# A change to a kernel

A Trainium2 kernel in raw Bass. Each change is traced through the code before it is run; then its result is given, and at the end why.

## The inputs

From the reference program:

~~~python
D_MODEL = 1024
BATCH = 1
SEQ = 1024
DEPTH = 1
GLA_HEADS = 4
GLA_DK = 64
GLA_DV = 128
GLA_QK_WIDTH = GLA_HEADS * GLA_DK
GLA_WIDTH = GLA_HEADS * GLA_DV
GATE_RANK = 16
GATE_NORMALIZER = 16.0
CHUNK = 64
CONV_WIDTH = D_MODEL // 2
CONV_GROUPS = 8
CONV_K = 3
MIX_WIDTH = GLA_WIDTH + CONV_WIDTH
D_FF = int(math.ceil(8 * D_MODEL / 3 / 256) * 256)
NORM_EPS = 1e-6
COL_Q = GLA_QK_WIDTH
COL_K = GLA_QK_WIDTH
COL_V = GLA_WIDTH
COL_G = GLA_WIDTH
COL_A = GATE_RANK
COL_CB = CONV_WIDTH
COL_CC = CONV_WIDTH
COL_CH = CONV_WIDTH
IN_COLS = COL_Q + COL_K + COL_V + COL_G + COL_A + COL_CB + COL_CC + COL_CH
CHUNK_2 = 128
A_WIDTH = D_MODEL
A_GROUPS = 8
A_GROUP_DIM = A_WIDTH // A_GROUPS
N_HEADS = 16
HEAD_DIM = 64
B_WIDTH = N_HEADS * HEAD_DIM
DILATED_PATTERNS = ((128, 1), (512, 4), (2048, 16))
BLOCK = 128
N_BRANCHES = 2
EPS = 1e-6
NEG_INF = -1e30
IN_COLS_2 = 3 * A_WIDTH + 4 * B_WIDTH + N_BRANCHES * D_MODEL
_drawn_inputs = setup_inputs
def setup_inputs(seed=0):
    out = dict(first_inputs(seed))
    for name, value in second_inputs(seed + 1).items():
        if name != "x":
            out[name + "_2"] = value
    return out
def setup_inputs(seed=0):
    import zlib
    import numpy as np
    out = dict(_drawn_inputs(seed))
    spreads = {}
    factors = {'b_gate': 8.0,
     'gla_norm_g': 6.447,
     'norm2_g': 4.673,
     'norm_f_g': 2.711,
     'b_s_2': 8.289,
     'g_v_2': 24.472}
    for name, (base, spread) in spreads.items():
        noise = np.random.default_rng([zlib.crc32(name.encode()), seed]).standard_normal(out[name].shape)
        drawn = base * np.exp(spread * noise) if base else spread * noise
        out[name] = __import__('jax').numpy.asarray(drawn.astype(out[name].dtype))
    for name, factor in factors.items():
        out[name] = (out[name] * factor).astype(out[name].dtype)
    return out
~~~

## The kernel

This version passes the check below. Parts that the changes do not touch are left out, as marked.

~~~python
import concourse.bass as bass
from concourse import mybir
from contextlib import ExitStack
import numpy as np
P = 128
D = 1024
S = 1024
KT = D // P
HALF = 512
EPS = 1e-6
GLA_HEADS, DK, DV, CHUNK, RANK = 4, 64, 128, 64, 16
NCH = S // CHUNK
NBLK = S // P
D_FF = 2816
HEADS, DH = 16, 64
PAIRS = HEADS // 2
U_A = 0
U_Q, U_K, U_V, U_G = 1, 3, 5, 9
U_CONV = 13
# ... lines 20 to 24 left out
U_DOWN = U_DUO + 2 * DUOS
DOWN_TILES = (8, 8, 6)
U_W, V_DIRECT, V_DUOS = 101, 6, 17
V_DUO = U_W + V_DIRECT
U_ATT = V_DUO + 2 * V_DUOS
# ... lines 30 to 35 stand in the diff
    if U_GU <= c < U_DOWN:
        tile, up = (c - U_GU) // 2, (c - U_GU) % 2
        return 33 + 2 * tile + up + 8 * (tile // 8)
    if U_DOWN <= c < U_W:
        n, m = (c - U_DOWN) // 8, (c - U_DOWN) % 8
        return (49, 73, 93)[n] + m
    if U_W <= c < V_DUO:
        return W_QKV + c - U_W
    if V_DUO <= c < U_ATT:
        q, s = (c - V_DUO) // 2, (c - V_DUO) % 2
        if is_av(q):
            return W_AV + av_tile(q) + s
# ... lines 48 to 54 stand in the diff
    return q >= 13
def is_qkv(q):
    return not (is_av(q) or is_au(q))
def av_tile(q):
    return 2 * (q - 1)
# ... lines 60 to 67 left out
class Unit:
    def __init__(self, c, reg=None, a=0):
        self.c, self.reg, self.a = c, reg, a
    def plus(self, n):
        return Unit(self.c + n, self.reg, self.a)
    @property
    def slot(self):
        return self.c % 2
    def count(self, n=0):
        return self.c + n if self.reg is None else self.reg * self.a + (self.c + n)
    def turn(self, scale, n):
        k = scale * (self.c // 2 + n - (DUOS if self.c >= U_DOWN else 0) - (V_DUOS if self.c >= U_ATT else 0))
        return k if self.reg is None else self.reg * (scale * self.a // 2) + k
class Pair:
    def __init__(self, off, reg=None):
        self.off, self.reg = off, reg
    def count(self, per, k):
        k += per * self.off
        return k if self.reg is None else self.reg * per + k
    def unit(self, m):
        c = U_ATT + 4 * self.off + m
        return Unit(c) if self.reg is None else Unit(c, self.reg, 4)
    def index(self, per=1, k=0):
        return self.count(per, k)
# ... lines 92 to 105 left out
PE_STEPS = [x.split("/") for x in PE_STEPS]
# ... lines 107 to 114 left out
PE_REST = "t0 t1//o0 t2//o1 t3//o2 t4//o3 t5//o4 t6//o5 t7//o6//o7//".split("/")
REST = "X0 O p0 X1 p1 w z X2 p2 X3 p3 X4 p4 X5 p5 X6 p6 X7 p7"
def steps(text, before=True, done=True, head=True, first=True):
    for x in text.split():
# ... lines 119 to 121 left out
            yield kind, n
AT_Z = 3
AT_TURN = {6: (0, 1, 2, 3), 7: (4, 5, 6, 7), 8: (8, 9), 9: (10, 11)}
AT_KV = (10, 11)
AT_SCORES = (12, 17)
# ... lines 127 to 132 stand in the diff
def two_blocks(nc, xT, weights, vecs, gate_up, mix_w, mix_b, dist, logm, ident, out):
    f32, f32r = mybir.dt.float32, mybir.dt.float32r
    ALU = mybir.AluOpType
    ACT = mybir.ActivationFunctionType
    ctx = ExitStack()
    with ctx:
        at = {}
        top = (nc.sbuf_base + 63) // 64 * 64
        def place(name, cols, dt=f32, offset=None, rows=P):
            nonlocal top
            shape = [rows] + (list(cols) if isinstance(cols, (list, tuple)) else [cols])
            size = 4 * int(np.prod(shape[1:]))
            if offset is None:
# ... lines 146 to 148 left out
        XH = place("x_hi", [KT, S], f32r)
        XL = place("x_lo", [KT, S], f32r)
        WK = place("work", [20, S])
        XR = place("residual", [KT, S])
        wk, xr = at["work"], at["residual"]
        WR = place("w_raw", [2, KT, P])
        WH = place("w_hi", [2, KT, P], f32r)
        WL = place("w_lo", [2, KT, P], f32r)
        VEC = place("vectors", VECS)
        IDN = place("identity", P)
        ONES = place("ones", P)
        R = place("rstd", S)
        RT = place("rstd_tokens", [4, NBLK])
# ... lines 162 to 165 left out
        TMP = 16
# ... lines 167 to 169 left out
        VS = [place(f"gla_v_states{h}", [NCH, DV], f32, (xr, wk + U_V * 4096)[h // 2] + h % 2 * 8192)
              for h in range(GLA_HEADS)]
        KS = place("gla_k_s", [2, S], f32, xr + 4 * 4096)
# ... lines 173 to 194 left out
        AG = place("att_a_gate", S, f32, wk + 16 * 4096)
        SBG = place("att_b_gate", S, f32, wk + 17 * 4096)
        GAB = place("att_gates", [2, S], f32, wk + 18 * 4096)
# ... lines 198 to 209 left out
        R1 = WK[:, 19]
# ... lines 211 to 216 left out
        PD = psum("dense", [P, 2, S])
        PA = psum("aux", [P, 4, HALF])
        def dram(name, n):
            return nc.dram_tensor(name, (n, P, S), f32, kind="Internal").ap()
        d_x, d_qkv, d_mix = dram("kept_x", KT), dram("kept_qkv", 3 * KT), dram("kept_mixed", KT)
# ... lines 222 to 226 left out
        def sem(name):
            return ctx.enter_context(nc.semaphore(name))
        x_in = [sem(f"x_in{k}") for k in range(KT)]
        vec_in, tab_in, gat_in = sem("vec_in"), sem("tab_in"), [sem("gat_in0"), sem("gat_in1")]
        consts = sem("consts")
        w_raw = [sem("w_raw0"), sem("w_raw1")]
        w_hi, w_lo, mm_done, evac = sem("w_hi"), sem("w_lo"), sem("mm_done"), sem("evac")
# ... lines 234 to 240 stand in the diff
        s_t, m_t, mh, m_ready = sem("silu_done"), sem("m_t"), sem("mh"), sem("m_ready")
        z_mm, z_abs, z_add, ga, gd = sem("z_mm"), sem("z_abs"), sem("z_add"), sem("gla_act"), sem("gla_dve")
        g_tp, g_tc, kv_mm, st_c = sem("g_tp"), sem("g_tc"), sem("kv_mm"), sem("state_c")
        g_const, sc_mm, sc_cp, sc_sel, o_mm = sem("g_const"), sem("sc_mm"), sem("sc_cp"), sem("sc_sel"), sem("o_mm")
# ... lines 245 to 266 left out
        ld = [sem("ld0"), sem("ld1")]
        a_in = [sem(f"y_a_in{t}") for t in range(3)]
        m1 = sem("merged")
        fin, fin_pool, fin_act, outs = sem("fin"), sem("fin_pool"), sem("fin_act"), sem("outs")
        turns = sem("turns")
        def vec(c, n=1):
            return VEC[:, c:c + n]
        def one(t):
            return t.rearrange("p a n -> p (a n)")
        SQ_NORM2, SQ_F, SQ_V, SQ_END = 8, 16, 32, 40
        LD_GA, LD_GB, LD_X = 0, 16, 24
# ... lines 278 to 283 left out
        def half(p, i):
# ... lines 285 to 310 left out
        def bank(b):
# ... lines 312 to 326 left out
        def _(sp):
            def load(u):
                if u.c >= 2:
                    sp.wait_ge(w_lo, u.count(-1))
                sp.dma_start(WR[:, u.slot].rearrange("p k c -> p (k c)"),
                             weights[where(u.c) if u.reg is None else u.count()]).then_inc(w_raw[u.slot], 16)
# ... lines 333 to 386 left out
            for s in range(2):
                u = Unit(U_DOWN + s)
                sp.dma_start(WR[:, u.slot].rearrange("p k c -> p (k c)"), weights[where(u.c)]
                             ).then_inc(w_raw[u.slot], 16)
# ... lines 391 to 403 left out
            def load_mix(g):
                if g >= 2:
                    sp.wait_ge(mixed, g - 1)
                for r, src in enumerate((mix_w, mix_b)):
                    sp.dma_start(MIXES[:, g % 2, r], src[:, g * P:(g + 1) * P]).then_inc(gat_in[g % 2], 16)
# ... lines 409 to 415 left out
            def load_qk(j, h, first):
# ... lines 417 to 419 left out
                for t, sm, c in ((Q2, q_in, 0), (K2, k_in, 1)):
                    src = d_qkv[3 * j + c, h * DH:(h + 1) * DH, :]
                    sp.dma_start(t[0:DH], src).then_inc(sm, 16)
                    sp.dma_start(t[DH:P], src).then_inc(sm, 16)
# ... lines 424 to 442 left out
            for m in range(2):
                u = Unit(U_ATT + m)
                sp.dma_start(WR[:, u.slot].rearrange("p k c -> p (k c)"), weights[where(u.c)]
                             ).then_inc(w_raw[u.slot], 16)
# ... lines 447 to 455 left out
            with sp.Fori(0, PAIRS - 1) as j:
                load_qk(j, 1, False)
                load(Unit(U_ATT + 2, j, 4))
                load(Unit(U_ATT + 3, j, 4))
# ... lines 460 to 462 left out
                load(Unit(U_ATT + 4, j, 4))
                load(Unit(U_ATT + 5, j, 4))
            load_qk(PAIRS - 1, 1, False)
            for m in range(4):
                load(Unit(U_ATT + 4 * (PAIRS - 1) + 2 + m))
# ... lines 468 to 470 left out
            sp.wait_ge(vt_tp, 2 * PAIRS)
            for k in range(KT):
                if k >= 3:
                    sp.wait_ge(x_ready, 32 + k - 3 + 1)
# ... lines 475 to 486 stand in the diff
            for k in range(KT):
                fetch(d_ga[k], evac, U_PA + k + 1)
                if k == 0:
                    sp.wait_ge(sp_x, 16 * 2 * KT)
                fetch(d_yb[k], m_ready, 22 + k + 1)
                load(Unit(U_PA + k + 3))
            sp.wait_ge(sp_t[1], 16 * (12 + KT))
            for k in range(KT):
                load(Unit(U_PB + k + 3))
# ... lines 496 to 513 stand in the diff
            def split(u):
                pool.wait_ge(w_hi, u.count(1))
                for at4 in (slice(0, 4), slice(4, 8)):
                    last = pool.tensor_tensor(WL[:, u.slot, at4], WR[:, u.slot, at4],
                                              WH[:, u.slot, at4].bitcast(f32), ALU.subtract)
                last.then_inc(w_lo, 1)
            def splits(c, n):
                if n >= 2:
                    with pool.Fori(0, n // 2) as i:
                        split(Unit(c, i, 2))
                        split(Unit(c + 1, i, 2))
                if n % 2:
                    split(Unit(c + n - 1))
            pool.memset(ONES[:], 1.0).then_inc(consts, 1)
            for u in range(2, U_OUT + 2):
                split(Unit(u))
                if u == 3:
                    pool.wait_ge(rs, 1)
# ... lines 532 to 545 left out
            def lo_half(p, i):
                pool.wait_ge(*product(p, i, d_hi, w_hi))
                h = half(p, i)
                at4 = slice(4 * (h % 2), 4 * (h % 2) + 4)
                pool.tensor_tensor(WL[:, h // 2, at4], quarter(p, i), WH[:, h // 2, at4].bitcast(f32),
                                   ALU.subtract).then_inc(*((d_lo, 1) if i < 6 else (w_lo, 2)))
# ... lines 552 to 560 left out
            for q in range(V_DUOS):
                for i in range(7):
                    lo_half(DUOS + q, i)
                    if i == 2 and group(q) is not None:
                        mask(group(q))
            splits(U_ATT, 2)
            def stage(pair, m, before=None, done=None, head=True):
                if m == 1 and done:
                    gate_y(done[0])
                if before:
                    split(pair.unit(m).plus(1))
                if m == 1:
                    pool.wait_ge(gated, pair.count(2, 1))
                    pool.wait_ge(mx_in, pair.count(16, 16))
                    pool.tensor_tensor(MXL[:], MXL[:], AG[:], ALU.mult).then_inc(ya_up, 1)
            def gate_y(pair):
                pool.wait_ge(yh, pair.count(4, 4))
                pool.wait_ge(gated, pair.count(2, 2))
                pool.tensor_tensor(Y[:], Y[:], SBG[:], ALU.mult).then_inc(yb_up, 1)
# ... lines 580 to 591 stand in the diff
                pe.wait_ge(w_hi, u.count(1))
                pe.wait_ge(w_lo, u.count(1))
                if u.c >= 2 and not banks:
                    pe.wait_ge(evac, u.count(-1))
                order = [(t, k) for t in range(2) for k in range(nk)]
                if ready:
                    order = [(t, k) for k in range(nk) for t in range(2)]
                for g, (t, k) in enumerate(order):
                    dst = PD[:, u.slot, t * HALF:(t + 1) * HALF]
                    if ready and t == 0:
                        pe.wait_ge(ready[0], ready[1] + k + 1)
                    if banks and k == 0:
                        for there in banks[t]:
                            pe.wait_ge(*there)
                    tok = slice(t * HALF, (t + 1) * HALF)
                    hi, lo = (H[k][:, tok], L[k][:, tok]) if isinstance(H, list) else (H[:, k, tok], L[:, k, tok])
                    pe.matmul(dst, WH[:, u.slot, k], hi, start=(k == 0), stop=False)
                    pe.matmul(dst, WH[:, u.slot, k], lo, start=False, stop=False)
                    last = pe.matmul(dst, WL[:, u.slot, k], hi, start=False, stop=(k == nk - 1))
                    if t == 1 and k == nk - 1:
                        last.then_inc(mm_done, 1)
                    elif half is not None and k == nk - 1:
                        last.then_inc(half, 1)
                    if between:
                        between(g)
            def units(c, n, **kw):
                if n >= 2:
                    with pe.Fori(0, n // 2) as i:
                        unit(Unit(c, i, 2), **kw)
                        unit(Unit(c + 1, i, 2), **kw)
                if n % 2:
                    unit(Unit(c + n - 1), **kw)
            def token_sums(count, src, bank=0, blocks=range(NBLK)):
                pe.wait_ge(acc, count)
# ... lines 626 to 628 left out
                last.then_inc(ss, 1)
            def spread(n, diagonals, bank=0, halves=range(2)):
                pe.wait_ge(dg, n)
                for t in halves:
                    last = pe.matmul(PA[:, bank + t], ONES[:], diagonals[:, t * HALF:(t + 1) * HALF],
                                     start=True, stop=True)
                last.then_inc(spr, 1)
            def beside(**steps):
                return lambda g: [f() for f in steps.get(f"g{g}", ())]
# ... lines 638 to 640 left out
            def rank_part(k):
                if k == 0:
                    pe.wait_ge(w_lo, 1)
                pe.wait_ge(x_ready, k + 1)
                for t in range(2):
                    tok = slice(t * HALF, (t + 1) * HALF)
                    dst = PD[0:2 * RANK, 0, tok]
                    pe.matmul(dst, WH[:, 0, k, 0:2 * RANK], XH[:, k, tok], start=(k == 0), stop=False)
                    last = pe.matmul(dst, WH[:, 0, k, 0:2 * RANK], XL[:, k, tok], start=False, stop=(k == KT - 1))
                if k == KT - 1:
                    last.then_inc(mm_done, 1)
            def q_part(k):
                if k == 0:
                    pe.wait_ge(w_hi, 2)
                    pe.wait_ge(w_lo, 2)
                for t in range(2):
                    tok = slice(t * HALF, (t + 1) * HALF)
                    dst = PD[:, 1, tok]
# ... lines 659 to 661 left out
                if k == KT - 1:
                    last.then_inc(mm_done, 1)
# ... lines 664 to 668 left out
            def gate_logits():
                pe.wait_ge(tab_in, 48)
                pe.wait_ge(a_there, 1)
# ... lines 672 to 676 left out
            def turn(n):
                if n < 4:
                    src = KS[:, n // 2]
                    pe.wait_ge(gd, 11 + 2 * (n // 2))
                else:
                    src = WK[:, U_V + n // 2 - 2]
# ... lines 683 to 702 left out
            def scores(j):
# ... lines 704 to 709 left out
                for b in range(NBLK):
                    tok = slice(b * P, (b + 1) * P)
# ... lines 712 to 749 left out
            unit(Unit(U_GU), ready=(x_ready, 16),
                 between=beside(g8=[lambda: token_sums(16, WK[:, TMP + 2])],
# ... lines 752 to 808 left out
            for n, tiles in enumerate(DOWN_TILES):
                of = [kept(8 * n + k) for k in range(tiles)]
# ... lines 811 to 815 left out
            unit(Unit(U_W), ready=(x_ready, 24), between=beside(
                g8=[lambda: token_sums(31, WK[:, TMP + 2]), lambda: token_sums(32, WK[:, TMP + 3], 2)],
                g15=[lambda: spread(3, WK[:, 8]), lambda: spread(4, WK[:, TMP + 3], 2)]))
# ... lines 819 to 853 left out
            def score_chunk(pair, m, n):
                i, c, w = chunks_of(m)[n]
                base, sb = steps_before(m), m % 2
                bank = 0 if sb and n % 2 else 2
# ... lines 858 to 866 left out
                dst = PA[:, bank, 0:w]
# ... lines 868 to 870 left out
            def turn_p(pair, m, k):
                base, sb = steps_before(m), m % 2
                bank = k % 2 if sb else 1
# ... lines 874 to 883 left out
            def weigh_v(pair, m, k):
# ... lines 885 to 889 left out
                dst = PA[:, 3, lo:HALF]
# ... lines 891 to 893 left out
            def stage(pair, m, before=None, **have):
                def between(g):
                    for kind, n in steps(PE_STEPS[m % 2][g], before=bool(before), first=m == 0):
                        if kind == "s":
                            score_chunk(pair, m, n)
                        elif kind == "t":
                            turn_p(*before, n)
                        elif kind == "o":
                            weigh_v(*before, n)
                        else:
                            v_transposes(pair, n)
                banks = None
                if pair.reg is None and pair.off == 0 and m == 0:
                    banks = [(joined, 4 * (DUOS + V_DUOS))], [(evac, U_ATT), (b_lo, 9)]
                unit(pair.unit(m), between=between, banks=banks)
            all_stages(pe, stage)
            def rest(g):
                for kind, k in steps(PE_REST[g + 1]):
                    (turn_p if kind == "t" else weigh_v)(Pair(PAIRS - 1), 3, k)
            rest(-1)
            unit(Unit(U_PA), ready=(x_ready, 32), between=rest)
# ... lines 915 to 940 stand in the diff
                    act.wait_ge(mm_done, u.count(-1))
                act.copy(WH[:, u.slot], WR[:, u.slot]).then_inc(w_hi, 1)
            def splits(c, n):
                if n >= 2:
                    with act.Fori(0, n // 2) as i:
                        split(Unit(c, i, 2))
                        split(Unit(c + 1, i, 2))
                if n % 2:
                    split(Unit(c + n - 1))
            def square(src, n, scale=1.0):
                if n >= 2:
                    act.wait_ge(acc, n - 1)
                act.activation(WK[:, TMP + n % 2], src, ACT.Square, scale=scale).then_inc(sq, 1)
            def root(n, cols=slice(0, NBLK)):
                act.wait_ge(rr, n)
                act.activation(RT[:, n % 4, cols], RT[:, n % 4, cols], ACT.Sqrt).then_inc(rt, 1)
            def rstd(n, dst=R[:], bank=0):
                act.wait_ge(spr, n)
                act.copy(dst, one(PA[:, bank:bank + 2])).then_inc(rs, 1)
# ... lines 960 to 962 left out
            for k in range(KT):
                act.wait_ge(x_in[k], 16)
                act.activation(XH[:, k], XR[:, k], ACT.Copy, scale=vec(V_G1 + k)).then_inc(xh, 1)
                if k == 0:
                    act.wait_ge(w_raw[0], 16)
                    act.copy(WH[:, 0, :, 0:RANK], WR[:, 0, :, 0:RANK]).then_inc(w_hi, 1)
                if k == 1:
                    act.wait_ge(w_raw[1], 16)
                    act.copy(WH[:, 1], WR[:, 1]).then_inc(w_hi, 1)
# ... lines 972 to 975 left out
            for u in range(1, U_OUT):
# ... lines 977 to 1000 left out
                for n in AT_TURN.get(u, ()):
# ... lines 1002 to 1004 left out
                    src = PA[:, n % 4].rearrange("p (b f) -> p b f", f=P)
                    if i < 2:
                        act.copy(KTOK[:, blocks, i * P:(i + 1) * P], src).then_inc(g_tc, 1)
                    else:
                        of = VS[i - 2][:].rearrange("p (b e) d -> p e b d", e=2)
                        act.copy(of[rows_v(0), 0, blocks], src[rows_v(0)])
                        act.copy(of[rows_v(1), 1, blocks], src[rows_v(1)]).then_inc(g_tc, 1)
# ... lines 1012 to 1024 left out
                if u in AT_O:
                    h = AT_O.index(u)
                    act.wait_ge(o_mm, h + 1)
                    act.copy(MIXED[h], one(PA[:, 2:4])).then_inc(o_cp, 1)
# ... lines 1029 to 1031 left out
                    act.activation(GSQ, MIXED[h], ACT.Square).then_inc(o_sq, 1)
# ... lines 1033 to 1036 left out
                for k in AT_SPLIT.get(u, ()):
# ... lines 1038 to 1041 left out
                    act.copy(MIX_H[k], MIXED[k]).then_inc(xh, 1)
            def hi_part(k, src, scale=None):
                if scale is None:
                    act.copy(XH[:, k], src).then_inc(xh, 1)
                else:
                    act.activation(XH[:, k], src, ACT.Copy, scale=scale).then_inc(xh, 1)
# ... lines 1048 to 1066 left out
            def hi_again(e, t, p=0):
                act.wait_ge(mm_done, units_before(p))
                act.wait_ge(t_sum, 4 if p < DUOS else 8)
                tok = slice(t * HALF, (t + 1) * HALF)
# ... lines 1071 to 1266 left out
            for q in range(V_DUOS):
# ... lines 1268 to 1297 left out
                else:
                    u = Unit(U_ATT)
                    act.wait_ge(w_raw[u.slot], u.turn(16, 1))
                    act.wait_ge(prod, 6 * p + 5)
                    act.copy(WH[:, u.slot], WR[:, u.slot]).then_inc(w_hi, 1)
                    act.wait_ge(right_in, 16)
                    act.wait_ge(prod, 6 * p + 6)
                    act.copy(XHV[:, 0, :, HALF:S], RIGHT_IN[:]).then_inc(b_hi, 1)
# ... lines 1306 to 1315 left out
            def p_hi(pair, m, k):
                base, sb = steps_before(m), m % 2
                lo = max(0, k - 4 * sb) * P
                bank = k % 2 if sb else 1
# ... lines 1320 to 1322 left out
                act.copy(PH[:, k % 2, lo:HALF], PA[:, bank, lo:HALF]).then_inc(ph, 1)
            def o_part(pair, m):
                act.wait_ge(pv, pair.count(24, steps_before(m) + 4 + 4 * (m % 2)))
                act.copy(OT[0:DH], PA[DH:P, 3]).then_inc(o_half, 1)
            def gate(pair, m):
# ... lines 1328 to 1330 left out
                dst = (AG[:], SBG[:], GAB[:, 0], GAB[:, 1])[m]
                act.wait_ge(evac, u.count(1))
                act.activation(dst, WK[:, 12 + u.slot], ACT.Tanh, scale=0.5).then_inc(g_act, 1)
            def store(pair, m):
                if m == 0:
                    act.wait_ge(ya_up, pair.count(1, 1))
                    act.dma_start(d_ya[pair.index()], MXL[:]).then_inc(sp_ya, 16)
                elif m >= 2:
                    act.wait_ge(g_act, pair.count(4, m + 1))
                    act.dma_start((d_ga, d_gb)[m - 2][pair.index()], GAB[:, m - 2]).then_inc(sp_t[m - 2], 16)
            def store_y(pair):
                act.wait_ge(yb_up, pair.count(1, 1))
                act.dma_start(d_yb[pair.index()], Y[:]).then_inc(sp_x, 16)
            def stage(pair, m, before=None, done=None, head=True):
                if m == 1 and not done:
                    act.wait_ge(sp_mx[3], 32)
                for kind, n in steps(ACT_STEPS[m % 2], bool(before), bool(done), head, m < 2):
# ... lines 1348 to 1365 left out
                    elif kind == "v" and m == 1:
# ... lines 1367 to 1369 left out
                        act.copy(VHL[:, :, 4 * n:4 * n + 4, 0:DH].rearrange("p h b d -> p b h d"),
                                 PA[:, n].rearrange("p (b h d) -> p b h d", h=2, d=DH)).then_inc(v_hi, 1)
# ... lines 1372 to 1374 left out
            act.wait_ge(mm_done, U_PA)
            for kind, k in steps(REST):
# ... lines 1377 to 1380 left out
                elif kind == "w":
                    split(Unit(U_PA + 1))
# ... lines 1383 to 1385 left out
            o_part(final, 3)
            gate(final, 3)
            store(final, 3)
            split(Unit(U_PA + 2))
# ... lines 1390 to 1399 stand in the diff
                if k:
                    split(Unit(U_PA + k + 2))
                loaded(n)
                if k == 0:
                    for t in range(2):
                        act.wait_ge(sp_t[t], 16 * (12 + KT))
                    act.wait_ge(sp_x, 16 * 2 * KT)
                act.activation(MH[:, k], WK[:, TMP + n % 2], ACT.Copy, scale=0.5).then_inc(mh, 1)
            for k in range(KT):
# ... lines 1409 to 1433 stand in the diff
                dve.wait_ge(made, n)
                if scale is None:
                    dve.tensor_tensor(L[:, k], src, H[:, k].bitcast(f32), ALU.subtract).then_inc(ready, 1)
                else:
                    dve.scalar_tensor_tensor(L[:, k], src, scale, H[:, k].bitcast(f32),
                                             ALU.mult, ALU.subtract).then_inc(ready, 1)
            def add_square(n, first, dst, src=None):
                src = WK[:, TMP + n % 2] if src is None else src
                dve.wait_ge(sq, n + 1)
                if first:
                    dve.tensor_copy(dst, src).then_inc(acc, 1)
                else:
                    dve.wait_ge(acc, n)
                    dve.tensor_tensor(dst, dst, src, ALU.add).then_inc(acc, 1)
            def mean_recip(n, width=D, bank=0, cols=slice(0, NBLK)):
                dst = RT[:, n % 4, cols]
                dve.wait_ge(ss, n)
                chain(dve.tensor_scalar(dst, PA[:, bank, cols], 1.0 / width, EPS, ALU.mult, ALU.add))
                dve.reciprocal(dst, dst).then_inc(rr, 1)
            def diagonals(n, dst, blocks=range(NBLK)):
                dve.wait_ge(rt, n)
                b0, b1 = blocks[0], blocks[-1] + 1
                dve.tensor_tensor(dst[:, b0 * P:b1 * P].rearrange("p (b t) -> p b t", t=P),
                                  IDN[:].unsqueeze(1).to_broadcast([P, b1 - b0, P]),
                                  RT[:, n % 4, b0:b1].unsqueeze(2).to_broadcast([P, b1 - b0, P]),
                                  ALU.mult).then_inc(dg, 1)
            nonlocal_cv = [0]
            def chain(ins):
                nonlocal_cv[0] += 1
                ins.then_inc(cv, 1)
                dve.wait_ge(cv, nonlocal_cv[0])
            def scaled(u, dst):
                dve.wait_ge(mm_done, u.count(1))
                return dve.tensor_tensor(dst, PD[:, u.slot], R[:], ALU.mult).then_inc(evac, 1)
            dve.wait_ge(vec_in, 16)
            dve.wait_ge(w_hi, 1)
            dve.tensor_tensor(WH[:, 0, :, RANK:2 * RANK], WR[:, 0, :, 0:RANK], WH[:, 0, :, 0:RANK].bitcast(f32),
                              ALU.subtract).then_inc(w_lo, 1)
            for k in range(KT):
                lo_part(k, XR[:, k], k + 1, vec(V_G1 + k))
                if k == 1:
                    dve.wait_ge(w_hi, 2)
                    dve.tensor_tensor(WL[:, 1], WR[:, 1], WH[:, 1].bitcast(f32), ALU.subtract).then_inc(w_lo, 1)
            for k in range(KT):
                add_square(k, k == 0, WK[:, TMP + 2])
            def raw(u):
                dve.wait_ge(mm_done, u + 1)
                dve.tensor_copy(WK[:, u], PD[:, u]).then_inc(evac, 1)
            dve.wait_ge(mm_done, 1)
            dve.tensor_copy(WK[0:2 * RANK, 0], PD[0:2 * RANK, 0]).then_inc(evac, 1)
# ... lines 1484 to 1488 left out
            dve.wait_ge(rs, 1)
            for u, rows in ((0, slice(0, 2 * RANK)), (1, slice(0, P))):
                dve.tensor_tensor(WK[rows, u], WK[rows, u], R[rows], ALU.mult).then_inc(a_there, 1)
            def gla_gates(stage):
                for j in range(2):
# ... lines 1494 to 1497 left out
                    if stage == 1:
                        dve.wait_ge(ga, 5 + 2 * j)
                        dve.scalar_tensor_tensor(q, q, DK ** -0.5, E, ALU.mult, ALU.mult).then_inc(gd, 1)
# ... lines 1501 to 1507 left out
                    if stage == 2:
                        dve.wait_ge(ga, 9 + j)
                        dve.tensor_tensor(KS[:, j], k, E, ALU.mult).then_inc(gd, 1)
                        dve.wait_ge(gd, 11 + 2 * j)
                        dve.tensor_tensor(k, k, Z, ALU.mult).then_inc(gd, 1)
            def gla_decays():
# ... lines 1514 to 1522 left out
                for j in range(2):
                    dve.wait_ge(gd, 1 + j)
                    dve.tensor_tensor_scan(ZB[j], RESET, ZZ[j], 0.0, ALU.mult, ALU.add).then_inc(gd, 1)
            def gla_states(j):
                for h in (2 * j, 2 * j + 1):
                    chain(dve.memset(VS[h][rows_s(0), 0], 0.0))
                for c in range(NCH - 1):
                    if c % 8 == 0:
                        dve.wait_ge(kv_mm, 2 * j + c // 8 + 1)
                    for p in range(2):
# ... lines 1533 to 1535 left out
                        dve.scalar_tensor_tensor(VS[h][rows_s(c + 1), c + 1], VS[h][r, c], DEC[r, h, c:c + 1],
                                                 PA[r, 2 * p + blk // 4, blk % 4 * DV:(blk % 4 + 1) * DV],
                                                 ALU.mult, ALU.add).then_inc(st_c, 1)
# ... lines 1539 to 1561 left out
            for u in range(U_OUT):
                T, A = WK[:, TMP], WK[:, TMP + 1]
                c, part = (u - U_CONV) // 3, (u - U_CONV) % 3
# ... lines 1565 to 1625 left out
            def lo_again(n, e, t):
                dve.wait_ge(b_hi, n + 1)
                tok = slice(t * HALF, (t + 1) * HALF)
# ... lines 1629 to 1717 left out
            for n in range(3):
                for k in range(KT):
# ... lines 1720 to 1724 left out
                    if n == 2:
                        lo_part(k, XR[:, k], 24 + k + 1, GG[:, k:k + 1])
                        for t in range(2):
                            m = SQ_F + 2 * k + t
                            dve.wait_ge(sq, m + 1)
                            dst = WK[:, TMP + 2 + t]
# ... lines 1731 to 1798 left out
            for q in range(V_DUOS):
# ... lines 1800 to 1843 left out
                dve.tensor_tensor(ONE[:, right], UB[:], bank(B5), ALU.add).then_inc(evac, 2)
            gated_pair(V_DUOS - 1)
            def plain(u, dst):
                dve.wait_ge(mm_done, u.count(1))
                dve.tensor_copy(dst, PD[:, u.slot]).then_inc(evac, 1)
            def biased(pair, m, n):
# ... lines 1850 to 1852 left out
                bank = 0 if sb and n % 2 else 2
# ... lines 1854 to 1865 left out
            def normed(pair, m, b):
# ... lines 1867 to 1870 left out
                dve.reciprocal(STAT[:, 3, b:b + 1], STAT[:, 2, b:b + 1]).then_inc(rl, 1)
                dve.wait_ge(rl, n)
                dve.tensor_scalar(p, p, STAT[:, 3, b:b + 1], None, ALU.mult).then_inc(pn, 1)
            def p_lo(pair, m, k):
                base, sb = steps_before(m), m % 2
                lo = max(0, k - 4 * sb) * P
                bank = k % 2 if sb else 1
# ... lines 1878 to 1880 left out
            def o_out(pair, m):
# ... lines 1882 to 1885 left out
                dve.tensor_tensor(Y[h * DH:(h + 1) * DH, sb * HALF:(sb + 1) * HALF], PA[0:DH, 3],
                                  OT[0:DH], ALU.add).then_inc(yh, 1)
# ... lines 1888 to 1926 left out
            for kind, k in steps(REST):
# ... lines 1928 to 1931 left out
                elif kind == "z":
                    dve.wait_ge(g_act, final.count(4, 2))
                    plain(final.unit(3), WK[:, 12 + final.unit(3).slot])
# ... lines 1935 to 1937 left out
            def loaded(n):
                dve.wait_ge(ld[n % 2], 16 * (n // 2 + 1))
                return WK[:, TMP + n % 2]
            for k in range(KT):
                n = LD_GA + 2 * k + 1
                u = Unit(U_PA + k)
                dve.wait_ge(mm_done, u.c + 1)
                src = loaded(n - 1)
                dve.scalar_tensor_tensor(XR[:, k], src, 1.0, PD[:, u.slot], ALU.add, ALU.mult
                                         ).then_inc(evac, 1)
                lo_part(k, WK[:, TMP + n % 2], 22 + k + 1, 0.5, H=MH, L=ML, made=mh, ready=m_ready)
            for k in range(KT):
                u = Unit(U_PB + k)
                src = loaded(LD_GB + k)
                dve.wait_ge(mm_done, u.c + 1)
                T = WK[:, TMP + 2]
                dve.scalar_tensor_tensor(T, src, 1.0, PD[:, u.slot], ALU.add, ALU.mult).then_inc(evac, 1)
                dve.wait_ge(evac, u.c + 1)
# ... lines 1956 to 1993 stand in the diff
    from concourse.bass_utils import run_bass_kernel_spmd
    f = {k: np.asarray(v) for k, v in inputs.items()}
    def columns(w):
        k, n = w.shape
        t = w.reshape(k // P, P, n // P, P).transpose(2, 1, 0, 3)
        if k < D:
            t = np.concatenate([t, np.zeros((n // P, P, (D - k) // P, P), w.dtype)], axis=2)
# ... lines 2001 to 2004 left out
    a = np.concatenate([a, np.zeros((D, P - RANK), a.dtype)], axis=1)
    conv = np.stack([columns(cc), columns(ch), columns(cb)], axis=1).reshape(12, P, D)
# ... lines 2007 to 2009 left out
    for _, tiles, _ in FFN:
        parts.append(np.stack([gate[tile:tile + tiles], up[tile:tile + tiles]], axis=1).reshape(2 * tiles, P, D))
        parts.append(columns(down[tile * P:(tile + tiles) * P]))
        tile += tiles
    au, av, agate, q, k, v, bgate, ga, gb = (columns(w2[:, i * D:(i + 1) * D]) for i in range(9))
# ... lines 2015 to 2027 left out
    count = sum(((d % r == 0) & (d <= w)).astype(np.float64) for w, r in ((128, 1), (512, 4), (2048, 16)))
    count = count * (d >= 0)
# ... lines 2030 to 2045 left out
~~~

## The check

Each version is built for the chip and then run in the instruction-level simulator with its race detector on. The run must end, and the outputs must be finite and agree with the reference within bounds. A version can fail by a data race, a semaphore race, a deadlock, NaN or inf, wrong values, a read of memory that it has not written, or a refusal by the build. The simulator fills memory that was never written with NaN and refuses most reads of bytes that still belong to an earlier tile.

## Change 1, to the kernel above

~~~diff
--- before.py
+++ after.py
@@ -30,6 +30,7 @@
 W_AV, W_QKV, W_AU = 101, 109, 133
 U_PA, U_PB, U_WO = 173, 181, 189
 UNITS = 197
+RUN = UNITS + 8
 V_G1, V_BG, V_GN, V_CW, V_G2, V_GF, V_H2, V_GV, V_FIN, V_SL = 0, 8, 10, 11, 23, 31, 39, 47, 55, 63
 VECS = V_SL + HEADS
 def where(c):
@@ -48,7 +49,7 @@
         if is_au(q):
             return W_AU + au_tile(q) + s
         return W_QKV + qkv_tile(q) + s
-    return c
+    return c if c < UNITS else c - 8
 def is_av(q):
     return 1 <= q < 5
 def is_au(q):
@@ -127,6 +128,7 @@
 AT_O = (13, 15, 18, 20)
 AT_NORM = (14, 16, 19, 21)
 ENDED_BY_DVE, ENDED_BY_ACT = (0, 1, 2, 4, 5, 7), (3, 6)
+STORED_BY_ACT = (2, 3, 6)
 AT_SILU = 12
 AT_SPLIT = {21: (0, 1, 2), 22: (3, 4), 23: (5, 6), 24: (7,)}
 GD_ALL = 14
@@ -234,7 +236,7 @@
         xh, x_ready = sem("xh"), sem("x_ready")
         sq, acc, ss, rr, rt = sem("sq"), sem("acc"), sem("ss"), sem("rr"), sem("rt")
         dg, spr, rs = sem("diagonal"), sem("spread"), sem("rstd_there")
-        a_there, last_half = sem("a_there"), sem("last_half")
+        a_there = sem("a_there")
         sp_r1, r1_in, x_sc = sem("sp_r1"), sem("r1_in"), sem("x_scaled")
         sp_right, right_in = sem("sp_right"), sem("right_in")
         cv, conv_out = sem("dve_step"), sem("conv_out")
@@ -475,12 +477,12 @@
                 sp.dma_start(XR[:, k % 3], d_ya[k]).then_inc(a_in[k % 3], 16)
             n = 0
             used = []
-            def fetch(src, by, count):
+            def fetch(src, by, count, cols=slice(0, S)):
                 nonlocal n
                 if n >= 2:
                     sp.wait_ge(*used[n - 2])
                 used.append((by, count))
-                sp.dma_start(WK[:, TMP + n % 2], src).then_inc(ld[n % 2], 16)
+                sp.dma_start(WK[:, TMP + n % 2, cols], src).then_inc(ld[n % 2], 16)
                 n += 1
             load(Unit(U_PA + 2))
             sp.wait_ge(sp_t[0], 16 * (12 + KT))
@@ -496,18 +498,25 @@
                 fetch(d_gb[k], evac, U_PB + k + 1)
             sp.wait_ge(sp_r1, 16)
             sp.dma_start(R1, d_r1[0]).then_inc(r1_in, 16)
+            def put(t, k):
+                if t and k in ENDED_BY_ACT:
+                    sp.wait_ge(fin_act, ENDED_BY_ACT.index(k) + 1)
+                else:
+                    sp.wait_ge(fin, KT + ENDED_BY_DVE.index(k) + 1 if t else k + 1)
+                tok = slice(t * HALF, (t + 1) * HALF)
+                sp.dma_start(out[k][:, tok], XR[:, k, tok]).then_inc(outs, 16)
+            for i in range(2 * KT):
+                t, k = i // KT, i % KT
+                if U_WO + i + 3 < RUN:
+                    load(Unit(U_WO + i + 3))
+                tok = slice(t * HALF, (t + 1) * HALF)
+                fetch(d_x[k][:, tok], evac, U_WO + i + 1, tok)
+                if i >= 14:
+                    for k in range(4 * (i - 14), 4 * (i - 14) + 4):
+                        put(0, k)
             for k in range(KT):
-                if U_WO + k + 3 < UNITS:
-                    load(Unit(U_WO + k + 3))
-                fetch(d_x[k], evac, U_WO + k + 1)
-            for t in range(2):
-                tok = slice(t * HALF, (t + 1) * HALF)
-                for k in range(KT):
-                    if k in ENDED_BY_ACT:
-                        sp.wait_ge(fin_act, len(ENDED_BY_ACT) * t + ENDED_BY_ACT.index(k) + 1)
-                    else:
-                        sp.wait_ge(fin, ENDED_BY_DVE.index(k) + len(ENDED_BY_DVE) * t + 1)
-                    sp.dma_start(out[k][:, tok], XR[:, k, tok]).then_inc(outs, 16)
+                if k not in STORED_BY_ACT:
+                    put(1, k)
             sp.wait_ge(outs, 16 * 2 * KT)
         @block.gpsimd
         def _(pool):
@@ -580,12 +589,11 @@
             all_stages(pool, stage)
             split(Unit(U_PA + 1))
             gate_y(Pair(PAIRS - 1))
-            splits(U_PA + 2, UNITS - U_PA - 2)
-            for t in range(2):
-                pool.wait_ge(rs, 6 + t)
-                for k in ENDED_BY_ACT:
-                    dst = XR[:, k, t * HALF:(t + 1) * HALF]
-                    pool.tensor_tensor(dst, dst, R[:, t * HALF:(t + 1) * HALF], ALU.mult).then_inc(fin_pool, 1)
+            splits(U_PA + 2, RUN - U_PA - 2)
+            pool.wait_ge(rs, 6)
+            for k in ENDED_BY_ACT:
+                dst = XR[:, k, HALF:S]
+                pool.tensor_tensor(dst, dst, R[:, HALF:S], ALU.mult).then_inc(fin_pool, 1)
         @block.tensor
         def _(pe):
             def unit(u, H=XH, L=XL, nk=KT, ready=None, between=None, half=None, banks=None):
@@ -915,26 +923,46 @@
             units(U_PA + 1, 7)
             unit(Unit(U_PB), H=MH, L=ML, ready=(m_ready, 22))
             units(U_PB + 1, 7, H=MH, L=ML)
-            unit(Unit(U_WO), ready=(x_ready, 40))
-            units(U_WO + 1, 6)
-            def last_sums(t):
-                pe.wait_ge(acc, SQ_END + KT - 1)
-                pe.wait_ge(sq, SQ_END + KT + t)
-                for b in range(4 * t, 4 * t + 4):
-                    tok = slice(b * P, (b + 1) * P)
-                    pe.matmul(PA[:, 2 * t, b:b + 1], WK[:, 0, tok], ONES[:, 0:1], start=True, stop=False)
-                    last = pe.matmul(PA[:, 2 * t, b:b + 1], WK[:, 2 + (KT - 1) % 2, tok], ONES[:, 0:1],
-                                     start=False, stop=True)
+            def half_unit(i, between=None):
+                u, t = Unit(U_WO + i), i // KT
+                pe.wait_ge(w_hi, u.count(1))
+                pe.wait_ge(w_lo, u.count(1))
+                pe.wait_ge(evac, u.count(-1))
+                tok = slice(t * HALF, (t + 1) * HALF)
+                dst = PD[:, u.slot, tok]
+                for k in range(KT):
+                    if i == 0:
+                        pe.wait_ge(x_ready, 40 + k + 1)
+                    pe.matmul(dst, WH[:, u.slot, k], XH[:, k, tok], start=(k == 0), stop=False)
+                    pe.matmul(dst, WH[:, u.slot, k], XL[:, k, tok], start=False, stop=False)
+                    last = pe.matmul(dst, WL[:, u.slot, k], XH[:, k, tok], start=False, stop=(k == KT - 1))
+                    if k == KT - 1:
+                        last.then_inc(mm_done, 1)
+                    if between:
+                        between(k)
+            def end_sums(t, of):
+                pe.wait_ge(*((sq, SQ_END + 2 * KT) if of else (acc, SQ_END + (2 * KT - 1 if t else KT))))
+                src = WK[:, 2 + (2 * KT - 1) % 2] if of else WK[:, 0]
+                for b in range(4):
+                    last = pe.matmul(PA[:, 1 - of, 4 * t + b:4 * t + b + 1],
+                                     src[:, (4 * t + b) * P:(4 * t + b + 1) * P], ONES[:, 0:1],
+                                     start=True, stop=True)
                 last.then_inc(ss, 1)
-            unit(Unit(U_WO + 7), half=last_half, between=beside(
-                g11=[lambda: last_sums(0)],
-                g15=[lambda: spread(6, WK[:, 1], 0, range(1))]))
-            last_sums(1)
-            spread(7, WK[:, 1], 0, range(1, 2))
+            def end_spread(t, bank):
+                pe.wait_ge(dg, 6 + t)
+                pe.matmul(PA[:, bank], ONES[:], WK[:, 1, t * HALF:(t + 1) * HALF], start=True, stop=True
+                          ).then_inc(spr, 1)
+            beside_half = {8: beside(g6=[lambda: end_sums(0, 0)]), 10: beside(g2=[lambda: end_spread(0, 0)]),
+                           15: beside(g5=[lambda: end_sums(1, 0)])}
+            for i in range(2 * KT):
+                half_unit(i, beside_half.get(i))
+            end_sums(1, 1)
+            end_spread(1, 3)
+            end_spread(1, 2)
         @block.scalar
         def _(act):
             def split(u):
-                if u.reg is None and u.c >= UNITS:
+                if u.reg is None and u.c >= RUN:
                     return
                 act.wait_ge(w_raw[u.slot], u.turn(16, 1))
                 if u.c >= 2:
@@ -1390,10 +1418,10 @@
             store_y(final)
             def loaded(n):
                 act.wait_ge(ld[n % 2], 16 * (n // 2 + 1))
-            def gains(t):
+            def gains():
                 for i, k in enumerate(ENDED_BY_ACT):
-                    dst = XR[:, k, t * HALF:(t + 1) * HALF]
-                    act.wait_ge(fin_pool, len(ENDED_BY_ACT) * t + i + 1)
+                    dst = XR[:, k, HALF:S]
+                    act.wait_ge(fin_pool, i + 1)
                     act.activation(dst, dst, ACT.Copy, scale=vec(V_FIN + k)).then_inc(fin_act, 1)
             for k in range(KT):
                 n = LD_GA + 2 * k + 1
@@ -1409,25 +1437,27 @@
                 split(Unit(U_PB + k + 2))
                 act.wait_ge(m1, k + 1)
                 hi_part(k, XR[:, k], 0.5)
-            for k in range(KT):
-                split(Unit(U_WO + k + 2))
-                n = SQ_END + k
-                if k >= 2:
-                    act.wait_ge(acc, n - 1)
-                if k < KT - 1:
-                    act.wait_ge(evac, U_WO + k + 1)
-                    act.activation(WK[:, 2 + n % 2], XR[:, k], ACT.Square).then_inc(sq, 1)
             act.preload_act_table(ACT.Sqrt)
-            for t in range(2):
+            for i in range(2 * KT):
+                t, k = i // KT, i % KT
                 tok = slice(t * HALF, (t + 1) * HALF)
-                act.wait_ge(evac, U_WO + KT + t)
-                act.activation(WK[:, 2 + n % 2, tok], XR[:, KT - 1, tok], ACT.Square).then_inc(sq, 1)
-                root(6 + t, slice(4 * t, 4 * t + 4))
-                if t:
-                    gains(0)
-                act.wait_ge(spr, 6 + t)
-                act.copy(R[:, tok], PA[:, t]).then_inc(rs, 1)
-            gains(1)
+                split(Unit(U_WO + i + 2))
+                if i >= 2:
+                    act.wait_ge(acc, SQ_END + i - 1)
+                act.wait_ge(evac, U_WO + i + 1)
+                act.activation(WK[:, 2 + i % 2, tok], XR[:, k, tok], ACT.Square).then_inc(sq, 1)
+                if i == KT:
+                    root(6, slice(0, 4))
+            root(7, slice(4, 8))
+            act.wait_ge(spr, 8)
+            act.copy(R[:, HALF:S], PA[:, 2]).then_inc(rs, 1)
+            gains()
+            for k in STORED_BY_ACT:
+                if k in ENDED_BY_ACT:
+                    act.wait_ge(fin_act, ENDED_BY_ACT.index(k) + 1)
+                else:
+                    act.wait_ge(fin, KT + ENDED_BY_DVE.index(k) + 1)
+                act.dma_start(out[k][:, HALF:S], XR[:, k, HALF:S]).then_inc(outs, 16)
         @block.vector
         def _(dve):
             def lo_part(k, src, n, scale=None, H=XH, L=XL, made=xh, ready=x_ready):
@@ -1956,38 +1986,41 @@
                 dve.tensor_tensor(XR[:, k], XR[:, k], T, ALU.add).then_inc(m1, 1)
                 dve.wait_ge(m1, k + 1)
                 lo_part(k, XR[:, k], 40 + k + 1, 0.5)
-            for k in range(KT):
-                u = Unit(U_WO + k)
-                src = loaded(LD_X + k)
-                if k == 0:
-                    dve.wait_ge(r1_in, 16)
-                dve.scalar_tensor_tensor(src, src, vec(V_GF + k), R1, ALU.mult, ALU.mult).then_inc(x_sc, 1)
-                dve.wait_ge(x_sc, KT + k + 1)
-                if k < KT - 1:
-                    dve.wait_ge(mm_done, u.c + 1)
-                    dve.tensor_tensor(XR[:, k], PD[:, u.slot], src, ALU.add).then_inc(evac, 1)
-                    add_square(SQ_END + k, k == 0, WK[:, 0], WK[:, 2 + k % 2])
             def ended(t, tiles):
                 tok = slice(t * HALF, (t + 1) * HALF)
                 for k in tiles:
-                    dve.scalar_tensor_tensor(XR[:, k, tok], XR[:, k, tok], vec(V_FIN + k), R[:, tok],
+                    dve.scalar_tensor_tensor(XR[:, k, tok], XR[:, k, tok], vec(V_FIN + k), PA[:, 3 * t],
                                              ALU.mult, ALU.mult).then_inc(fin, 1)
-            for t in range(2):
+            for i in range(2 * KT):
+                u, t, k = Unit(U_WO + i), i // KT, i % KT
                 tok = slice(t * HALF, (t + 1) * HALF)
-                if t:
-                    dve.wait_ge(mm_done, UNITS)
-                else:
-                    dve.wait_ge(last_half, 1)
-                dve.tensor_tensor(XR[:, k, tok], PD[:, u.slot, tok], src[:, tok], ALU.add).then_inc(evac, 1)
-                if t:
-                    ended(0, ENDED_BY_DVE[:1])
-                if t:
-                    ended(0, ENDED_BY_DVE[1:2])
-                mean_recip(6 + t, bank=2 * t, cols=slice(4 * t, 4 * t + 4))
-                diagonals(6 + t, WK[:, 1], range(4 * t, 4 * t + 4))
-                if t:
-                    ended(0, ENDED_BY_DVE[2:])
-                dve.wait_ge(rs, 6 + t)
+                src = loaded(LD_X + i)[:, tok]
+                if i == 0:
+                    dve.wait_ge(r1_in, 16)
+                dve.scalar_tensor_tensor(src, src, vec(V_GF + k), R1[:, tok], ALU.mult, ALU.mult).then_inc(x_sc, 1)
+                dve.wait_ge(x_sc, KT + i + 1)
+                dve.wait_ge(mm_done, u.c + 1)
+                dve.tensor_tensor(XR[:, k, tok], PD[:, u.slot, tok], src, ALU.add).then_inc(evac, 1)
+                if i < 2 * KT - 1:
+                    add_square(SQ_END + i, k == 0, WK[:, 0, tok], WK[:, 2 + i % 2, tok])
+                if i == KT:
+                    dst = RT[:, 2, 0:4]
+                    dve.wait_ge(ss, 6)
+                    chain(dve.tensor_scalar(dst, PA[:, 1, 0:4], 1.0 / D, EPS, ALU.mult, ALU.add))
+                    dve.reciprocal(dst, dst).then_inc(rr, 1)
+                    diagonals(6, WK[:, 1], range(4))
+                if KT + 2 <= i < KT + 6:
+                    if i == KT + 2:
+                        dve.wait_ge(spr, 6)
+                    ended(0, range(2 * (i - KT - 2), 2 * (i - KT - 2) + 2))
+            part, dst = RT[:, 0, 4:8], RT[:, 3, 4:8]
+            dve.wait_ge(ss, 7)
+            chain(dve.tensor_scalar(part, PA[:, 1, 4:8], 1.0 / D, EPS, ALU.mult, ALU.add))
+            dve.wait_ge(ss, 8)
+            chain(dve.scalar_tensor_tensor(dst, PA[:, 0, 4:8], 1.0 / D, part, ALU.mult, ALU.add))
+            dve.reciprocal(dst, dst).then_inc(rr, 1)
+            diagonals(7, WK[:, 1], range(4, 8))
+            dve.wait_ge(spr, 7)
             ended(1, ENDED_BY_DVE)
 def kernel(**inputs):
     import concourse.bacc as bacc
~~~

### Trace

1. Hunks, in order.
   - `RUN = UNITS + 8` is 205, and `where` maps c of 197..204 to c-8.
   - `STORED_BY_ACT = (2, 3, 6)` is new; semaphore `last_half` goes.
   - SP: `fetch` gains `cols`; 16 half fetches of `d_x` and 13 loads; `put` issues from SP.
   - Pool: splits run to RUN; only the second half of tiles 3 and 6 is multiplied, after rs 6.
   - PE: `half_unit`, `end_sums` and `end_spread` use PD half slots and PA banks 0 to 3.
   - Act: split limit, 16 half squares, roots 6 and 7, one copy to R, gains, three stores.
   - DVE: 16 half evacuations, `ended` reads PA, rstd of half 1 from two partial sums.

2. Weight indices. U_WO = 189, so `half_unit(i)` uses c = 189+i. For i = 0..7 `where` gives 189..196; for i = 8, c = 197 gives 189; for i = 15, c = 204 gives 196. Half t = 1 therefore reuses the weights of tile k = i-8, matching `t, k = i // KT, i % KT`. Indices stay below 197.

3. Weight pipeline. The U_PB loop loads up to U_PB+10 = U_WO+2. The new loop loads U_WO+i+3 for i = 0..12, ending at 204. Act's earlier loop splits up to U_WO+1; the new one splits U_WO+2 to 204 and returns at 205 and 206. Pool's `splits(U_PA + 2, RUN - U_PA - 2)` covers 175..204, 30 units, an even Fori. Slot reuse: WR by `sp.wait_ge(w_lo, u.count(-1))`, WH by act's mm_done count(-1), WL by w_hi behind it. `mm_done` still rises once per c, so all counts agree.

4. PD. `pe.wait_ge(evac, u.count(-1))` at i = 2 (c = 191) asks 190, so unit 189, same slot, has been evacuated. DVE raises evac once per i. PD is [P, 2, S] f32, so a half slot is 2 KiB, one bank; DVE reads one slot while PE writes the other. At i = 0 PE waits x_ready 41..48, and every later half-unit follows in program order, so XH and XL are complete.

5. Could XR be overwritten while its old value is read? DVE writes XR[:, 0] after mm_done of unit 0, which follows x_ready 48. That count stands behind all eight `lo_part` reads, each of which waited for act's `xh`. The write is ordered.

6. Fetches. LD_X = 24, so i = 0 is n = 24, row TMP+0, waiting on used[22] = (evac, U_PB+7), which covers U_PB+6's reader. At i = 2 the wait is evac U_WO+1, the final reader of i = 0's row. DVE's `loaded(LD_X + i)` waits 16*(n//2+1), and the columns read, `[:, tok]`, are those fetched. `x_sc` wait KT+i+1 continues the base of 8.

7. Squares. sq and acc stand at 40 beforehand. Act at i writes WK[:, 2+i%2, tok] after acc 40+i-1, that is, after the add of i-2. DVE add i waits sq 41+i and, unless k == 0, acc 40+i. At i = 8 `first` is true and copies into the untouched second half of WK[:, 0]. The last add is i = 14, so acc ends at 55; square 15 stays in WK[:, 3] and sq reaches 56.

8. Sums. `end_sums(0, 0)` in unit 8 at k = 6 waits acc 48, after add 7: half 0 is complete. It writes PA[:, 1, 0:4], ss 6. `end_sums(1, 0)` in unit 15 waits acc 55, writes PA[:, 1, 4:8], ss 7. `end_sums(1, 1)` waits sq 56, reads WK[:, 3] second half, writes PA[:, 0, 4:8], ss 8. Each column is one start/stop matmul. The Trainium skill's PSUM page says `first_mm` clears bits over the bank and not data, so neighbouring columns survive. The sum of tile 7 enters once, by the second term.

9. Does any of this block? Act at i = 8 splits U_WO+10, squares, then `root(6)` waits rr 6. DVE at i = 8 adds, then waits ss 6, which PE issued before unit 8's mm_done. PE needed acc 48 only, from add 7, and act passed square 7 before. Then rr 6, rt 6, dg 6. PE in unit 10 at k = 2 waits dg 6; its weights were split already in act's i = 8 trip. No cycle. Unit 15 waiting acc 55 needs unit 14 only.

10. SP's in-line `put`. At i = 14 it fetches, then waits fin 1..4; DVE raises these at i = 10 and 11. At i = 15 it fetches, then waits fin 5..8, raised at i = 12 and 13. Neither depends on fetch 15. The inner loop reuses `k`, but the outer recomputes it. It closes.

11. PA bank 0 holds the rstd of half 0 (`end_spread(0, 0)`, spr 6). DVE reads it at i = 10..13 after `spr` 6. Could `end_sums(1, 1)` overwrite it during a read? That waits sq 56, behind act's evac U_WO+16, which DVE raises at i = 15 after those reads. Ordered. Bank 1's cols 0:4 are read at i = 8, and acc 55 comes later.

12. End of half 1. DVE reads PA[:, 1, 4:8] after ss 7 while PE may write bank 0: different banks. `part` in RT[:, 0, 4:8] holds sum/D+EPS; the second op adds PA[:, 0, 4:8]/D into RT[:, 3, 4:8], each chained. `root(7, slice(4, 8))` takes 7 % 4 = 3, and `diagonals(7, …)` the same row. dg 7 lets PE write bank 3 (spr 7) then bank 2 (spr 8). DVE reads bank 3 during the bank 2 write, and act reads bank 2: no shared bank. Each vector operation has one PSUM tensor input, as the Trainium skill demands.

13. Earlier users of banks 1 to 3 were attention reads by act and DVE; the first new PE write sits behind acc 48, raised by DVE long after, behind act's squares. WK rows 0 to 3 are first rewritten after unit 189 finishes, when every U_PB matmul is complete, so MH or ML would be dead wherever their unprinted placement lies.

14. Finish. rs had 5 earlier increments; the single new one gives 6, the value Pool waits for. The old wait for rs 7 is gone with its increment. R's second half is written by act's copy before it. Pool's XR tiles 3 and 6 follow squares and evacuations through that chain. `gains` waits fin_pool 1 and 2, giving fin_act 1 and 2.

15. `ended(1, …)` raises fin to 9..14. SP puts 0, 1, 4, 5, 7 and waits 9, 10, 12, 13, 14; act stores 2 (fin 11), 3 and 6 (fin_act 1, 2). Eight plus five plus three DMAs make 256 on `outs`. `ended(1)` rewrites tile 7 after ss 8, behind square 15's read. Issuing a DMA from act is permitted.

16. Weighing. No fault was found. The riskiest new access is the reuse of PA bank 0 by `end_sums(1, 1)` after DVE read its rstd straight from PSUM; `(sq, SQ_END + 2 * KT)`, through act's `act.wait_ge(evac, U_WO + i + 1)`, closes it. Unprinted lines leave slight doubt about counter bases, though the replaced code's constants agree. The forecast is a pass.

Verdict before the run: it passes the check (chance of passing: 88 in 100).

### Result

The version passed the check. It also gave the right result on a Trainium2 chip.

## Why change 1 passed

A near version failed with a data race:

~~~text
PsumBankConflict: PSUM bank conflict (core 0): PE WRITE(aux) and the earlier DVE READ(aux) both use PSUM bank 5, partitions 0-31, and nothing orders them: the earlier instruction is DVE instruction #1807 and engine PE is only synchronized with DVE instructions through #1806.
Prior Instruction I-16073 : DVE TensorScalarPtr wait:S[ss]>=7 out=[dt.float32@rstd_tokens_60_set+4:[[32, 128], [1, 4]]] in=[dt.float32@aux_set+516:[[2048, 128], [1, 4]], 0.0009765625, 0.000001] op0=AluOpType.mult reverse0=False op1=AluOpType.add reverse1=False apply_transpose=False is_tensor_scalar_addr=False is_scalar_tensor_tensor=False is_tensor_tensor_scan=False negate_second_output=False  update:S[dve_step]++1
[cut]
~~~

From that version to this one:

~~~diff
--- before.py
+++ after.py
@@ -945,5 +945,5 @@
                 src = WK[:, 2 + (2 * KT - 1) % 2] if of else WK[:, 0]
                 for b in range(4):
-                    last = pe.matmul(PA[:, 1, 4 * t + 4 * of + b:4 * t + 4 * of + b + 1],
+                    last = pe.matmul(PA[:, 1 - of, 4 * t + b:4 * t + b + 1],
                                      src[:, (4 * t + b) * P:(4 * t + b + 1) * P], ONES[:, 0:1],
                                      start=True, stop=True)
@@ -2018,5 +2018,5 @@
             chain(dve.tensor_scalar(part, PA[:, 1, 4:8], 1.0 / D, EPS, ALU.mult, ALU.add))
             dve.wait_ge(ss, 8)
-            chain(dve.scalar_tensor_tensor(dst, PA[:, 1, 8:12], 1.0 / D, part, ALU.mult, ALU.add))
+            chain(dve.scalar_tensor_tensor(dst, PA[:, 0, 4:8], 1.0 / D, part, ALU.mult, ALU.add))
             dve.reciprocal(dst, dst).then_inc(rr, 1)
             diagonals(7, WK[:, 1], range(4, 8))
~~~

The tightest place is the last half's two partial sums. DVE reads the first with `PA[:, 1, 4:8]` after `dve.wait_ge(ss, 7)`. Meanwhile PE goes on to `end_sums(1, 1)`, which waits only for `(sq, SQ_END + 2 * KT)`, that is 56. That count follows ACT's square 15, hence DVE's evacuation at i = 15, but not DVE's later read. No wait orders the two.

What keeps this legal is `PA[:, 1 - of, ...]`: with `of` = 1 the second sum goes to bank 0, so the unordered pair never shares a bank. Bank 0's earlier readers, `ended(0, ...)` at i = 10 to 13, precede evacuation 15 in DVE's queue, so sq 56 does cover them.

The near version wrote `PA[:, 1, 4 * t + 4 * of + b...]`: columns 8 to 11 of the same bank. The message shows the read, `aux_set+516` (512 + 4, so bank 1 of `aux`) under `wait:S[ss]>=7`, as #1807, with PE synchronized only through #1806. The PE writer is cut off, but the only PE write that the repair moves is that of `end_sums(1, 1)`: with `of` = 0 both versions write the same columns of bank 1. The columns are disjoint, but the PSUM page's rule is bank × quadrant, not address, and the message applies it.

The trace in hindsight. The forecast was right. Step 12 decided it: DVE reads bank 1 after ss 7 "while PE may write bank 0: different banks", which is exactly the pair that the near version put into one bank. Step 11 supplies the other half, that bank 0's old readers lie behind sq 56. Step 16 ranked that bank 0 reuse as riskiest; the near version's run points instead to step 12's pair.

Recounted: loads end at 204, `acc` ends at 55, `sq` at 56, `fin` at 14, `outs` at 256.

Step 13 rested on left-out lines for the placement of MH and ML and the earlier bank users; step 14 took its base of 5 from the replaced code's constants. The pass settles both for the simulator, and the chip's result was right.

To carry over. When a sum is split so that PE adds a late part while DVE already reads the early part, check that the two parts lie in different PSUM banks or quadrants or that a wait orders the read before the write; disjoint columns of one bank × quadrant do not suffice.
